# A change to a kernel

A Trainium2 kernel in Tile for eight cores. Each change is traced through the code before it is run; then its result is given, and at the end why.

## The inputs

From the reference program:

~~~python
D_MODEL = 1024
BATCH = 1
SEQ = 256
DEPTH = 1
CHUNK = 64
D_A = D_MODEL
CONV_A_WIDTH = 31
D_B = D_MODEL
CONV_B_WIDTH = 3
D_C = D_MODEL
POOL_WINDOWS = (2, 4, 8, 16)
N_POOL_GROUPS = len(POOL_WINDOWS)
GROUP_C = D_C // N_POOL_GROUPS
N_BRANCHES = 3
IN_COLS = 2 * D_A + 3 * D_B + D_C + N_BRANCHES * D_MODEL
N_EXPERTS = 16
N_EXPERT_GROUPS = 4
EXPERTS_PER_GROUP = N_EXPERTS // N_EXPERT_GROUPS
TOP_K = 2
D_EXPERT = D_MODEL // 2
LN_EPS = 1e-5
DEEPNORM_ALPHA = (2 * DEPTH) ** 0.25
DEEPNORM_BETA = (8 * DEPTH) ** -0.25
kernel_name = "hybrid_conv_pool_gated_moe_trunk"
_drawn_inputs = setup_float32
def setup_float32(seed: int = 0) -> dict:
    key = jax.random.key(0)
    ks = jax.random.split(key, 24)
    f32 = jnp.float32
    def nrm(k, shape, scale):
        return jax.random.normal(k, shape, f32) * scale
    L = DEPTH
    return {
        "x": nrm(ks[0], (BATCH, SEQ, D_MODEL), 1.0),
        "w_in": nrm(ks[1], (L, D_MODEL, IN_COLS), D_MODEL ** -0.5),
        "b_in": nrm(ks[2], (L, IN_COLS), 0.01),
        "conv_a_w": nrm(ks[3], (L, CONV_A_WIDTH, D_A), CONV_A_WIDTH ** -0.5),
        "conv_a_b": nrm(ks[4], (L, D_A), 0.01),
        "ln_a_g": 1.0 + nrm(ks[5], (L, D_A), 0.01),
        "ln_a_b": nrm(ks[6], (L, D_A), 0.01),
        "w_a_out": nrm(ks[7], (L, D_A, D_MODEL), D_A ** -0.5 * DEEPNORM_BETA),
        "conv_b_w": nrm(ks[8], (L, CONV_B_WIDTH, D_B), CONV_B_WIDTH ** -0.5),
        "w_b_out": nrm(ks[9], (L, D_B, D_MODEL), D_B ** -0.5 * DEEPNORM_BETA),
        "w_c_group": nrm(ks[10], (L, N_POOL_GROUPS, GROUP_C, GROUP_C), GROUP_C ** -0.5 * DEEPNORM_BETA),
        "c_scale": 1.0 + nrm(ks[11], (L, D_C), 0.01),
        "w_o": nrm(ks[12], (L, D_MODEL, D_MODEL), D_MODEL ** -0.5 * DEEPNORM_BETA),
        "b_o": nrm(ks[13], (L, D_MODEL), 0.01),
        "ln1_g": 1.0 + nrm(ks[14], (L, D_MODEL), 0.01),
        "ln1_b": nrm(ks[15], (L, D_MODEL), 0.01),
        "w_router": nrm(ks[16], (D_MODEL, N_EXPERTS), D_MODEL ** -0.5),
        "b_router": nrm(ks[17], (N_EXPERTS,), 0.01),
        "w_exp_gate": nrm(ks[18], (L, N_EXPERTS, D_MODEL, D_EXPERT), D_MODEL ** -0.5),
        "w_exp_up": nrm(ks[19], (L, N_EXPERTS, D_MODEL, D_EXPERT), D_MODEL ** -0.5),
        "w_exp_down": nrm(ks[20], (L, N_EXPERTS, D_EXPERT, D_MODEL), D_EXPERT ** -0.5 * DEEPNORM_BETA),
        "ln2_g": 1.0 + nrm(ks[21], (L, D_MODEL), 0.01),
        "ln2_b": nrm(ks[22], (L, D_MODEL), 0.01),
    }
def setup_float32(seed=0):
    import zlib
    import numpy as np
    out = dict(_drawn_inputs(seed))
    spreads = {}
    factors = {'b_in': 4.28,
     'conv_a_b': 4.279,
     'ln_a_g': 8.0,
     'ln_a_b': 8.0,
     'c_scale': 8.0,
     'b_o': 3.445,
     'ln1_g': 3.01,
     'ln2_g': 5.504,
     'ln2_b': 5.652}
    for name, (base, spread) in spreads.items():
        noise = np.random.default_rng([zlib.crc32(name.encode()), seed]).standard_normal(out[name].shape)
        drawn = base * np.exp(spread * noise) if base else spread * noise
        out[name] = __import__('jax').numpy.asarray(drawn.astype(out[name].dtype))
    for name, factor in factors.items():
        out[name] = (out[name] * factor).astype(out[name].dtype)
    return out
def setup_inputs():
    return {k: jnp.asarray(v).astype(jnp.bfloat16) for k, v in setup_float32(0).items()}
~~~

## The kernel

This version passes the check below. Parts that the changes do not touch are left out, as marked.

~~~python
import numpy as np
import ml_dtypes
import concourse.bass as bass
from concourse import mybir
DT = mybir.dt
BF, F16, F32, I32 = DT.bfloat16, DT.float16, DT.float32, DT.int32
ALU = mybir.AluOpType
ACT = mybir.ActivationFunctionType
AX = mybir.AxisListType
ALL = ("core_a", "core_b", "hbm")
GROUPS = [list(range(8))]
ALPHA = 2.0 ** 0.25
EPS = 1e-5
CAP = 64
FAR = 1000.0
def input_shard_spec():
    return {
        "conv_a_w": (None, None, ALL),
        "conv_a_b": (None, ALL),
        "ln_a_g": (None, ALL),
        "ln_a_b": (None, ALL),
        "w_a_out": (None, None, ALL),
# ... lines 23 to 31 left out
    }
def _pool_tables():
    t = np.arange(256)
    mats = np.zeros((4, 128, 2, 256), np.float32)
    inv = np.zeros((4, 256), np.float32)
    for g, w in enumerate((2, 4, 8, 16)):
        cnt = np.minimum(t + 1, w)
        m = ((t[:, None] <= t[None, :]) & (t[:, None] > t[None, :] - w)).astype(np.float32)
        m -= np.diag(cnt.astype(np.float32))
        mats[g] = m.reshape(2, 128, 256).transpose(1, 0, 2)
        inv[g] = 1.0 / cnt
    return mats, inv
def kernel(tc, ins, outs):
    nc = tc.nc
    V, S, P, T = nc.vector, nc.scalar, nc.gpsimd, nc.tensor
# ... lines 47 to 49 left out
    def after(inst, dep, why):
        tc.add_manual_dep(inst.ins, dep.ins.name,
                          mybir.DependencyInfo(mybir.DependencyClass.Sync, mybir.DependencyReason.DATA), reason=why)
# ... lines 53 to 68 left out
    ENG = mybir.EngineType
    with tc.sbuf_pool(name="w", bufs=1) as W, tc.sbuf_pool(name="act", bufs=1) as A, \
            tc.tile_pool(name="ps", bufs=1, space=bass.MemoryType.PSUM) as PS:
        NST = 12 + 32
        sta_in = A.tile([128, 12], F32, name="sta_in")
        sta = A.tile([128, 8, 12], F32, name="sta")
        aT_in = A.tile([128, 256], F16, name="aT_in")
        aT = A.tile([128, 8, 256], F16, name="aT")
        yb_in = A.tile([128, 256], BF, name="yb_in")
        ybT = A.tile([128, 8, 256], BF, name="ybT")
        mg_in = A.tile([128, 256], F16, name="mg_in")
        mgT = A.tile([128, 8, 256], F16, name="mgT")
        st1_in = A.tile([128, NST], F32, name="st1_in")
        st1 = A.tile([128, 8, NST], F32, name="st1")
        x1_in = A.tile([128, 2, 128], F16, name="x1_in")
        x1 = A.tile([128, 2, 8, 128], F16, name="x1")
        y_in = [A.tile([128, 2, 256], F16, name=f"y_in{q}") for q in range(4)]
        yr = [A.tile([128, 2, 256], F16, name=f"yr{q}") for q in range(4)]
        o_in = A.tile([128, 256], BF, name="o_in")
        og = [A.tile([128, 4, 256], BF, name=f"og{h}") for h in range(2)]
        slots = [(sta, sta), (aT, aT), (ybT, ybT), (mgT, mgT), (st1, st1), (x1, x1),
                 ("y0", 0), ("y1", 0), ("y2", 0), ("y3", 0), ("o0", 0), ("o1", 0)]
        shared = [sta, aT, ybT, mgT, st1, x1, *yr, *og]
        with tc.collective(replica_groups=GROUPS, shared_outs=[t[:] for t in shared], sems=len(slots)) as cc, \
                tc.manual_schedule(engines={ENG.PE, ENG.Activation, ENG.DVE, ENG.SP, ENG.Pool}):
            sem = {}
            for (k, _), sm_ in zip(slots, cc.sems):
                sem[k if isinstance(k, str) else id(k)] = sm_
            def gather(dst, src, pat="R p f -> S p R f", sizes=None):
                s_ = sem[id(dst)]
                inc = cc.remote_dma_broadcast_einops(dst[:], src[:], remote_sem=s_, repeat=pat, sizes=sizes)
                return lambda: cc.wait_inc(s_, inc, acquire=[dst[:]])
            def gatherT(dst, src):
                return gather(dst, src, "R (p o) f -> S (R p) o f", {"o": 8})
            xs = ins["x"][0]
            x_sb = A.tile([128, 2, 1024], BF, name="x_sb")
            xv = xs.rearrange("(b p) d -> p b d", p=128)
            nc.sync.dma_start(out=x_sb[:, 0, :], in_=xv[:, 0, :])
            nc.sync.dma_start(out=x_sb[:, 1, :], in_=xv[:, 1, :])
            ident = W.tile([128, 128], BF, name="ident")
            S.dma_start(out=ident[:], in_=idb_d[:, :])
            rows = W.tile([40, 128], BF, name="rows")
# ... lines 111 to 113 left out
            brow = W.tile([1, 4, 128], BF, name="brow")
            S.dma_start(out=brow[:, 0, :], in_=ins["conv_a_b"][:, :])
            rows2 = W.tile([8, 128], BF, name="rows2")
            P.dma_start(out=rows2[0:3, :], in_=ins["conv_b_w"][0])
            for i, nm in enumerate(("ln_a_g", "ln_a_b", "c_scale")):
                P.dma_start(out=rows2[3 + i:4 + i, :], in_=ins[nm][:, :])
            for i, nm in enumerate(("ln1_g", "ln1_b")):
                P.dma_start(out=rows2[6 + i:7 + i, :], in_=ins[nm][:, bass.ds(pid * 128, 128)])
            RW_A, R_BI, RW_B, R_LG, R_LB, R_CS, R_G1, R_B1 = 0, 31, 40, 43, 44, 45, 46, 47
            w_in = ins["w_in"][0]
            wt = {}
            def load_win(name, col0, ncols, off):
                t = W.tile([128, 8, ncols], BF, name="w_" + name, tag="tag_" + name)
                d = nc.sync.dma_start(out=t[:], in_=w_in[:, bass.ds(col0 + off, ncols)].rearrange("(o p) c -> p o c", p=128))
                wt[name] = t
                return d
# ... lines 130 to 136 left out
            pm = W.tile([128, 2, 256], BF, name="pm")
            nc.sync.dma_start(out=pm[:], in_=mats_d[bass.ds(grp * 128, 128), :].rearrange("p (b t) -> p b t", b=2))
            wc = W.tile([128, 2, 128], BF, name="wc")
            nc.sync.dma_start(out=wc[:], in_=ins["w_c_group"][0, 0].rearrange("(o p) c -> p o c", p=128))
            c16_sb = W.tile([128, 256], F16, name="c16_sb")
# ... lines 142 to 145 left out
            wro = W.tile([128, 16], BF, name="wro")
# ... lines 147 to 149 left out
            id16 = W.tile([128, 3, 128], F16, name="id16")
# ... lines 151 to 153 left out
            ones16 = W.tile([128, 128], F16, name="ones16")
            P.memset(ones16[:], 1.0)
            xres = A.tile([128, 2, 128], BF, name="xres")
            P.tensor_copy(xres[:], x_sb[:, :, bass.ds(pid * 128, 128)])
            ones_row = W.tile([1, 128], BF, name="ones_row")
            V.memset(ones_row[:], 1.0)
            warm = W.tile([128, 512], BF, name="warm")
            V.memset(warm[:], 0.0)
            mhalf = W.tile([128, 2], F32, name="mhalf")
            V.memset(mhalf[:], -0.5)
            onesf = W.tile([128, 128], F32, name="onesf")
            V.memset(onesf[:], 1.0)
            epsc = W.tile([128, 1], F32, name="epsc")
            V.memset(epsc[:], EPS)
            apad = A.tile([128, 288], F16, name="apad")
            V.memset(apad[:, 0:32], 0.0)
            u = A.tile([128, 260], F32, name="u")
            V.memset(u[:, 0:2], 0.0)
            dsc = W.tile([128, 8], F32, name="dsc")
            S.activation(dsc[:, 0:2], mhalf[:], ACT.Sigmoid)
            def trt(shape, dt, nm):
                return PS.tile(shape, dt, name=nm, tag="tr", bufs=2)
            def pjt(shape, nm):
                return PS.tile(shape, F32, name=nm, tag="pj", bufs=3)
            def smt(shape, nm, dt=F32):
                return PS.tile(shape, dt, name=nm, tag="sm")
            def warmup(n, dep=None):
                wps = PS.tile([128, 512], F32, name="wps", tag="conv1")
                for i in range(n):
                    m = T.matmul(wps[:], lhsT=warm[:, 0:128], rhs=warm[:], start=True, stop=True)
                    if i == 0 and dep is not None:
                        after(m, dep, "warm")
            warmup(8)
            xT = A.tile([128, 8, 256], BF, name="xT")
            for b in range(2):
# ... lines 189 to 193 left out
            vec = W.tile([128, 48], F32, name="vec")
            vec2 = W.tile([128, 8], F32, name="vec2")
            pr = smt([128, 40], "pr", BF)
            T.transpose(pr[:], rows[:], ident[0:40, 0:40])
            V.tensor_copy(vec[:, 0:40], pr[:])
            def col(i):
                return vec[:, i:i + 1] if i < 40 else vec2[:, i - 40:i - 39]
            diag = [W.tile([128, 128], BF, name=f"diag{k}") for k in range(31)]
            def build(k0, k1):
                for k in range(k0, k1):
                    if k % 3 == 2:
                        S.mul(diag[k][:], ident[:], col(RW_A + k))
                    else:
                        V.tensor_scalar(diag[k][:], ident[:], col(RW_A + k), None, op0=ALU.mult)
            build(0, 9)
            def proj(name):
                ps = pjt([128, 256], "ps_" + name)
                for o in range(8):
                    T.matmul(ps[:], lhsT=wt[name][:, o, :], rhs=xT[:, o, :], start=(o == 0), stop=(o == 7))
                return ps
            ps = proj("ag")
            sg = A.tile([128, 256], F32, name="sg")
            S.activation(sg[:], ps[:], ACT.Sigmoid, bias=col(R_BI + 1))
            build(9, 20)
            ps = proj("av")
            warmup(4)
            V.scalar_tensor_tensor(apad[:, 30:286], ps[:], col(R_BI), sg[:], op0=ALU.add, op1=ALU.mult)
            build(20, 31)
            pc = [PS.tile([128, 128], F32, name=f"pc{b}", tag=("conv0", "tr")[b], bufs=1 + b) for b in range(2)]
            for b in range(2):
                for k in range(31):
                    T.matmul(pc[b][:], lhsT=apad[:, b * 128 + k:b * 128 + k + 128], rhs=diag[k][:],
                             start=(k == 0), stop=False)
                T.matmul(pc[b][:], lhsT=ones_row[:], rhs=brow[:, 0, :], start=False, stop=True)
                bn = V.bn_stats(sta_in[:, 6 * b:6 * b + 6], pc[b][:])
            gather(sta, sta_in)()
            d = load_win("g1", 7168, 128, pid * 128)
            after(d, bn, "pace")
            load_win("g2", 8192, 128, pid * 128)
            invr = W.tile([1, 2, 256], F16, name="invr")
            nc.sync.dma_start(out=invr[:], in_=inv_d[bass.ds(grp, 1), :].rearrange("o (a t) -> o a t", a=2))
            wr = W.tile([128, 8, 16], BF, name="wr")
            g1k = W.tile([128, 2, 8], BF, name="g1k")
            brr = W.tile([1, 16], BF, name="brr")
            same_t = W.tile([128, 128], F32, name="same_t")
            sel_sb = W.tile([4, 128], BF, name="sel_sb")
            lnr = W.tile([4, 2, 256], BF, name="lnr")
            nc.sync.dma_start(out=wr[:], in_=ins["w_router"].rearrange("(p k) e -> p k e", k=8))
            for i, nm in enumerate(("ln1_g", "ln1_b")):
                nc.sync.dma_start(out=g1k[:, i, :], in_=ins[nm].rearrange("o (p k) -> (o p) k", k=8))
            nc.sync.dma_start(out=brr[:], in_=ins["b_router"][None, :])
            def late_loads():
                nc.sync.dma_start(out=same_t[:], in_=cf_d[:, :])
                nc.sync.dma_start(out=sel_sb[:], in_=sel_d[:, :])
                for i, nm in enumerate(("ln2_g", "ln2_b")):
                    nc.sync.dma_start(out=lnr[:, i, :], in_=ins[nm].rearrange("o (j c) -> (o j) c", j=4))
            def load_out(nm):
                t = W.tile([128, 8, 128], BF, name="o_" + nm)
                d = nc.sync.dma_start(out=t[:], in_=ins[nm][0].rearrange("(p o) c -> p o c", o=8))
                return t, d
            wao, _ = load_out("w_a_out")
            wbo, _ = load_out("w_b_out")
            ps = proj("xb")
            xb = A.tile([128, 256], F32, name="xb")
            S.activation(xb[:], ps[:], ACT.Identity, bias=col(R_BI + 4))
            pr2 = smt([128, 8], "pr2", BF)
            T.transpose(pr2[:], rows2[:], ident[0:8, 0:8])
# ... lines 261 to 264 left out
            def ln_coeffs(src, nm):
                mv = A.tile([128, 2, 2], F32, name=f"mv{nm}")
                agg = []
                for b in range(2):
                    agg.append(V.bn_aggr(mv[:, b, :], src[:, :, 6 * b:6 * b + 6]))
                rs = A.tile([128, 2], F32, name=f"rs{nm}")
                V.tensor_scalar(rs[:], mv[:, :, 1], EPS, None, op0=ALU.add)
                P.tensor_tensor(rs[:], rs[:], mhalf[:], op=ALU.pow)
                return mv, rs, agg[0]
            mva, rsa, _ = ln_coeffs(sta, "a")
            gbw = W.tile([128, 16], F32, name="gbw")
            P.tensor_scalar(gbw[:], wro[:], col(R_G1), None, op0=ALU.mult)
            g16 = W.tile([128, 2, 16], F16, name="g16")
# ... lines 278 to 280 left out
            xh = A.tile([128, 2, 128], F16, name="xh")
            for b in range(2):
                V.tensor_scalar(xh[:, b, :], pc[b][:], mva[:, b, 0:1], rsa[:, b:b + 1], op0=ALU.subtract, op1=ALU.mult)
                T.transpose(pta[:, b, :], xh[:, b, :], ident16)
            V.scalar_tensor_tensor(u[:, 2:258], pscc[:], col(R_BI + 3), xb[:], op0=ALU.add, op1=ALU.mult)
            sz = A.tile([128, 256], F32, name="sz")
            z = A.tile([128, 256], F32, name="z")
            ptf = pta[:].rearrange("p b t -> p (b t)")
            S.activation(sz[:], ptf, ACT.Sigmoid, bias=col(R_LB), scale=col(R_LG))
            V.tensor_scalar(z[:], ptf, col(R_LG), col(R_LB), op0=ALU.mult, op1=ALU.add)
            cv = A.tile([128, 256], F32, name="cv")
            V.tensor_scalar(cv[:], u[:, 0:256], col(RW_B), None, op0=ALU.mult)
            ao = V.tensor_tensor(aT_in[:], z[:], sz[:], op=ALU.mult)
            V.scalar_tensor_tensor(cv[:], u[:, 1:257], col(RW_B + 1), cv[:], op0=ALU.mult, op1=ALU.add)
            cu = A.tile([128, 2, 256], F16, name="cu")
            for b in range(2):
# ... lines 297 to 301 left out
            w_aT = gatherT(aT, aT_in)
            V.scalar_tensor_tensor(cv[:], u[:, 2:258], col(RW_B + 2), cv[:], op0=ALU.mult, op1=ALU.add)
            ybo = V.scalar_tensor_tensor(yb_in[:], psbb[:], col(R_BI + 2), cv[:], op0=ALU.add, op1=ALU.mult)
            w_yb = gatherT(ybT, yb_in)
            gk = W.tile([128, 2, 8, 16], F32, name="gk")
            for i in range(2):
                P.tensor_tensor(gk[:, i], wr[:], g1k[:, i, :].unsqueeze(2).broadcast_to([128, 8, 16]), op=ALU.mult)
            sow = A.tile([128, 2, 2, 32], F16, name="sow")
            P.memset(sow[:], 0.0)
            for hl in range(2):
                for b in range(2):
                    P.tensor_copy(sow[:, hl, b, 16 * b:16 * b + 16], id16[:, 1 + hl, bass.ds(pid * 16, 16)])
            yov = A.tile([128, 4, 2, 256], F16, name="yov")
            P.memset(yov[:], 0.0)
            gkr = W.tile([128, 32], F32, name="gkr")
            w_aT()
            w_yb()
            wo, d = load_out("w_o")
            after(d, ybo, "pace")
            late_loads()
            gts = []
            def gate(i):
                ps = proj(f"g{i}")
                g_ = A.tile([128, 256], F32, name=f"gt{i}")
                S.activation(g_[:], ps[:], ACT.Sigmoid, bias=col(R_BI + 6 + i))
                gts.append(g_)
            gate(0)
            V.tensor_reduce(gkr[:].rearrange("p (a e) -> p a e", a=2), gk[:].rearrange("p a k e -> p a e k"), AX.X, ALU.add)
            invb_p = smt([128, 256], "invb_p")
            for a_ in range(2):
                T.matmul(invb_p[:], lhsT=ones16[0:1, :], rhs=invr[:, a_, :], start=(a_ == 0), stop=(a_ == 1))
            invb = W.tile([128, 256], F32, name="invb")
# ... lines 334 to 336 left out
            pl = A.tile([128, 2, 256], F16, name="pl")
            for h in range(2):
# ... lines 339 to 342 left out
                V.tensor_tensor(pl[:, h, :], ps[:], invb[:], op=ALU.mult)
            S.activation(dsc[:, 2:4], gts[2][:, 0:2], ACT.Exp, scale=0.0)
            psa = pjt([128, 256], "ps_ya")
            for o in range(8):
# ... lines 347 to 350 left out
            ta = A.tile([128, 256], F32, name="ta")
            V.tensor_tensor(ta[:], psa[:], gts[0][:], op=ALU.mult)
            acc = A.tile([128, 256], F32, name="acc")
            V.scalar_tensor_tensor(acc[:], ps[:], col(R_CS), gts[2][:], op0=ALU.mult, op1=ALU.mult)
            V.tensor_tensor(acc[:], acc[:], ta[:], op=ALU.add)
            psb = pjt([128, 256], "ps_yb")
            for o in range(8):
                T.matmul(psb[:], lhsT=wbo[:, o, :], rhs=ybT[:, o, :], start=(o == 0), stop=(o == 7))
            tb = A.tile([128, 256], F32, name="tb")
            V.tensor_tensor(tb[:], psb[:], gts[1][:], op=ALU.mult)
            mgo = V.tensor_tensor(mg_in[:], acc[:], tb[:], op=ALU.add)
            gatherT(mgT, mg_in)()
            ptw = trt([128, 8, 128], BF, "ptw")
            for o in range(8):
                T.transpose(ptw[:, o, :], wo[:, o, :], ident[:])
            woT = W.tile([128, 8, 128], BF, name="woT")
            V.tensor_copy(woT[:, 0:4, :], ptw[:, 0:4, :])
            S.copy(woT[:, 4:8, :], ptw[:, 4:8, :])
            pgw = smt([128, 32], "pgw")
            T.matmul(pgw[:], lhsT=onesf[:], rhs=gkr[:], start=True, stop=True)
            pbr = pjt([128, 16], "pbr")
            T.matmul(pbr[:], lhsT=ones_row[:], rhs=brr[:], start=True, stop=True)
            lnb = W.tile([128, 2, 256], F32, name="lnb")
            pln = pjt([128, 2, 256], "pln")
            T.matmul(pln[:].rearrange("p a c -> p (a c)"), lhsT=sel_sb[:],
                     rhs=lnr[:].rearrange("p a c -> p (a c)"), start=True, stop=True)
            gb1 = W.tile([128, 2, 128], F32, name="gb1")
            pgb = pjt([128, 2, 128], "pgb")
            T.matmul(pgb[:].rearrange("p a c -> p (a c)"), lhsT=ones_row[:], rhs=brow[:, 2:4, :].rearrange("p a c -> p (a c)"),
                     start=True, stop=True)
            pwr = PS.tile([128, 8, 32], F32, name="pwr", tag="conv0")
            for o in range(8):
                T.matmul(pwr[:, o, :], lhsT=woT[:, o, :], rhs=g16[:].rearrange("p a e -> p (a e)"), start=True, stop=True)
            wrs = W.tile([128, 8, 16], F32, name="wrs")
            wrl = W.tile([128, 8, 16], F32, name="wrl")
            wrx = W.tile([128, 8, 32], BF, name="wrx")
            S.copy(wrl[:], pwr[:, :, 16:32])
            V.tensor_tensor(wrs[:], pwr[:, :, 0:16], wrl[:], op=ALU.add)
            V.tensor_copy(wrx[:, :, 0:16], wrs[:])
            V.tensor_tensor(wrx[:, :, 16:32], wrs[:], wrx[:, :, 0:16], op=ALU.subtract)
            pxr = trt([128, 3, 128], BF, "pxr")
            for b in range(2):
                T.transpose(pxr[:, b, :], xres[:, b, :], ident[:])
            T.transpose(pxr[:, 2, 0:1], brow[:, 1, :], ident[0:1, 0:1])
            boc = A.tile([128, 1], F32, name="boc")
            V.tensor_copy(boc[:], pxr[:, 2, 0:1])
            xrT = A.tile([128, 256], F32, name="xrT")
            V.tensor_scalar(xrT[:], pxr[:, 0:2, :].rearrange("p b t -> p (b t)"), ALPHA, boc[:], op0=ALU.mult, op1=ALU.add)
            S.copy(gb1[:], pgb[:])
            gw = A.tile([128, 2, 16], F32, name="gw")
            bwb = A.tile([128, 16], F32, name="bwb")
            V.tensor_copy(gw[:].rearrange("p a e -> p (a e)"), pgw[:])
            V.tensor_tensor(bwb[:], gw[:, 1, :], pbr[:], op=ALU.add)
            S.copy(lnb[:], pln[:])
            warmup(5)
            h1 = A.tile([128, 2, 128], F32, name="h1")
            lrl = A.tile([128, 2, 16], F32, name="lrl")
            lrv = st1_in[:, 12:44].rearrange("p (b e) -> p b e", b=2)
            pmr = smt([128, 2, 32], "pmr")
            for b in range(2):
                pmx = PS.tile([128, 128], F32, name=f"pmx{b}", tag=f"conv{b}")
                T.matmul(pmx[:], lhsT=ones_row[:], rhs=brow[:, 1, :], start=True, stop=False)
                for o in range(8):
                    T.matmul(pmx[:], lhsT=mgT[:, o, b * 128:(b + 1) * 128], rhs=wo[:, o, :],
                             start=False, stop=(o == 7))
                if b == 1:
                    for c in range(2):
                        T.matmul(pmr[:, c, :], lhsT=warm[:, 0:128], rhs=warm[:, 0:32], start=True, stop=False)
                        T.matmul(pmr[:, c, 0:16], lhsT=xrT[:, c * 128:(c + 1) * 128], rhs=gbw[:], start=False, stop=False, skip_group_check=True)
                        for o in range(8):
                            T.matmul(pmr[:, c, :], lhsT=mgT[:, o, c * 128:(c + 1) * 128], rhs=wrx[:, o, :],
                                     start=False, stop=(o == 7))
                V.scalar_tensor_tensor(h1[:, b, :], xres[:, b, :], ALPHA, pmx[:], op0=ALU.mult, op1=ALU.add)
                s1o = V.bn_stats(st1_in[:, 6 * b:6 * b + 6], h1[:, b, :])
            s1o = V.tensor_reduce(lrv, pmr[:].rearrange("p b (q e) -> p b e q", q=2), AX.X, ALU.add)
            gather(st1, st1_in)()
            h1g = A.tile([128, 2, 128], F32, name="h1g")
            V.tensor_tensor(h1g[:, 0, :], h1[:, 0, :], gb1[:, 0, :], op=ALU.mult)
            mvx, rsx, mvx_i = ln_coeffs(st1, "x")
            nmu = A.tile([128, 2], F32, name="nmu")
            V.tensor_scalar(nmu[:], mvx[:, :, 0], -1.0, None, op0=ALU.mult)
            l = A.tile([128, 2, 16], F32, name="l")
            V.tensor_reduce(l[:].rearrange("p b e -> p (b e)"), st1[:, :, 12:44].rearrange("p r f -> p f r"), AX.X, ALU.add)
            for b in range(2):
                V.scalar_tensor_tensor(l[:, b, :], gw[:, 0, :], nmu[:, b:b + 1], l[:, b, :], op0=ALU.mult, op1=ALU.add)
            for b in range(2):
                V.scalar_tensor_tensor(l[:, b, :], l[:, b, :], rsx[:, b:b + 1], bwb[:], op0=ALU.mult, op1=ALU.add)
            mx = A.tile([128, 2, 1], F32, name="mx")
            V.tensor_reduce(mx[:], l[:], AX.X, ALU.max)
            lt = V.tensor_tensor(l[:], l[:], mx[:].broadcast_to([128, 2, 16]), op=ALU.subtract)
            V.scalar_tensor_tensor(h1g[:, 0, :], gb1[:, 0, :], nmu[:, 0:1], h1g[:, 0, :], op0=ALU.mult, op1=ALU.add)
            xo = V.scalar_tensor_tensor(x1_in[:, 0, :], h1g[:, 0, :], rsx[:, 0:1], gb1[:, 1, :], op0=ALU.mult, op1=ALU.add)
            xp = A.tile([128, 128], F32, name="xp")
            P.tensor_scalar(xp[:], h1[:, 1, :], mvx[:, 1, 0:1], rsx[:, 1:2], op0=ALU.subtract, op1=ALU.mult)
            P.tensor_tensor(xp[:], xp[:], gb1[:, 0, :], op=ALU.mult)
            P.tensor_tensor(x1_in[:, 1, :], xp[:], gb1[:, 1, :], op=ALU.add)
            w_x1 = gather(x1, x1_in, "R p b c -> S p b R c")
            wg = [W.tile([128, 8, 512], BF, name=f"wg{e}") for e in range(2)]
            wu = [W.tile([128, 8, 512], BF, name=f"wu{e}") for e in range(2)]
            wd = [[W.tile([128, 4, 256], BF, name=f"wd{e}{q}") for q in range(4)] for e in range(2)]
# ... lines 451 to 457 left out
                for e in range(2):
                    s_ = ins["w_exp_down"][0, e].rearrange("(o p) c -> p o c", p=128)
                    chunks.append((wd[e][q][:], s_[:, :, 256 * q:256 * q + 256]))
            gates_at = {3: mgo, 8: s1o, 12: xo}
            for i, (o_, i_) in enumerate(chunks):
                d = nc.sync.dma_start(out=o_, in_=i_)
                if i in gates_at:
                    after(d, gates_at[i], "pace")
            ex = A.tile([128, 8, 2, 2], F32, name="ex")
            S.activation(ex[:].rearrange("p a b c -> p (a b c)"), l[:].rearrange("p b e -> p (b e)"), ACT.Exp)
            S.activation(dsc[:, 4:6], ex[:, 0, 0, :], ACT.Silu, scale=0.0)
            own = bass.ds(pid * 2, 2)
            exo = A.tile([128, 2, 2], F32, name="exo")
            P.tensor_copy(exo[:], ex[:].rearrange("p (b g) i j -> p b (g i j)", b=2)[:, :, own])
            hi = A.tile([128, 8, 2], F32, name="hi")
            lo = A.tile([128, 8, 2], F32, name="lo")
            V.tensor_tensor(hi[:], ex[:, :, :, 0], ex[:, :, :, 1], op=ALU.max)
            V.tensor_tensor(lo[:], ex[:, :, :, 0], ex[:, :, :, 1], op=ALU.min)
            t1 = A.tile([128, 8], F32, name="t1")
            t2 = A.tile([128, 8], F32, name="t2")
            t3 = A.tile([128, 8], F32, name="t3")
# ... lines 479 to 482 left out
            sc = A.tile([128, 2, 4], F32, name="sc")
            scf = sc[:].rearrange("p b g -> p (b g)")
            V.tensor_tensor(scf, t1[:], t2[:], op=ALU.add)
            cm = A.tile([128, 8, 4], F32, name="cm")
            V.tensor_tensor(cm[:], ex[:].rearrange("p a b c -> p a (b c)"), t2[:].unsqueeze(2).broadcast_to([128, 8, 4]), op=ALU.is_ge)
            best = A.tile([128, 2, 1], F32, name="best")
            V.tensor_reduce(best[:], sc[:], AX.X, ALU.max)
            V.tensor_tensor(sc[:], sc[:], best[:].broadcast_to([128, 2, 4]), op=ALU.is_ge)
            msk = A.tile([128, 2, 2], F16, name="msk")
# ... lines 492 to 494 left out
            cw = A.tile([128, 2, 2], F32, name="cw")
# ... lines 496 to 501 left out
            pcn = PS.tile([1, 2], F32, name="pcn", tag="conv0")
# ... lines 503 to 505 left out
            oh = A.tile([128, 4, CAP], F16, name="oh")
            V.tensor_tensor(oh[:], iota.unsqueeze(1).broadcast_to([128, 4, CAP]),
                            pps[:].rearrange("p b e -> p (b e)").unsqueeze(2).broadcast_to([128, 4, CAP]), op=ALU.is_equal)
            cnt = A.tile([1, 1], I32, name="cnt")
            V.tensor_reduce(cnt[:], pcn[:], AX.X, ALU.max)
            pos = A.tile([128, 2, 2], F32, name="pos")
            S.copy(pos[:], pps[:])
            w_x1()
            ohw = A.tile([128, 4, CAP], F16, name="ohw")
            P.tensor_tensor(ohw[:], oh[:], cw[:].rearrange("p b e -> p (b e)").unsqueeze(2).broadcast_to([128, 4, CAP]), op=ALU.mult)
            xg = A.tile([128, 8, 2 * CAP], F16, name="xg")
            for hh, (o0, n, tg, eng) in enumerate(((0, 3, "tr", S), (3, 2, "tr", V), (5, 2, "conv1", S), (7, 1, "sm", V))):
                pxg = PS.tile([128, n, 2 * CAP], F32, name="pxg", tag=tg, bufs=2 if tg == "tr" else 1)
# ... lines 519 to 524 left out
            with tc.If(nrt > CAP, preferred_fallthrough_block=False):
                cwo = A.tile([128, 2, 2], F32, name="cwo")
                far = A.tile([128, 2, 2], F32, name="far")
# ... lines 528 to 531 left out
                xa = A.tile([128, 8, 256], F16, name="xa")
# ... lines 533 to 537 left out
                with tc.For_i(0, 8) as it:
# ... lines 539 to 541 left out
                    for nm, tg, pp in (("w_exp_gate", "ag", pgo), ("w_exp_up", "av", puo)):
                        wo_ = W.tile([128, 8, 128], BF, name="wov_" + tg, tag="tag_" + tg)
# ... lines 544 to 547 left out
                    so_ = A.tile([128, 256], F32, name="so_")
                    ho = A.tile([128, 256], F16, name="ho")
                    S.activation(so_[:], pgo[:], ACT.Silu)
                    V.tensor_tensor(ho[:], so_[:], puo[:], op=ALU.mult)
                    wd_ = W.tile([128, 4, 256], BF, name="wov_d", tag="tag_xb")
                    P.dma_start(out=wd_[:], in_=ins["w_exp_down"][0, bass.ds(e_, 1), bass.ds(d_ * 128, 128), :].rearrange(
                        "e p (q c) -> p (e q) c", q=4))
                    for b in range(2):
                        for q in range(4):
                            pyo = pjt([128, 256], "pyo")
                            T.matmul(pyo[:], lhsT=ho[:, b * 128:(b + 1) * 128], rhs=wd_[:, q, :], start=True, stop=True)
                            V.scalar_tensor_tensor(yov[:, q, b, :], pyo[:], cwo[:, b, bass.ds(e_, 1)], yov[:, q, b, :],
                                                   op0=ALU.mult, op1=ALU.add)
            hT = A.tile([128, 2, 4, CAP], F16, name="hT")
            sw = A.tile([128, 2, 128], F16, name="sw")
            for e in range(2):
                pg = pjt([128, 4, CAP], "pg")
                pu = pjt([128, 4, CAP], "pu")
                for wt_, pp in ((wg[e], pg), (wu[e], pu)):
# ... lines 567 to 570 left out
                    if e == 0 and wt_ is wg[0]:
                        pow_ = smt([128, 2, 128], "pow_", F16)
                        for b in range(2):
                            T.transpose(pow_[:, b, :], ohw[:, 2 * b:2 * b + 2, :].rearrange("p e s -> p (e s)"), ident16)
                        V.tensor_copy(sw[:], pow_[:])
                sl = A.tile([128, 4, CAP], F32, name="sl", bufs=2)
                S.activation(sl[:], pg[:], ACT.Silu)
                V.tensor_tensor(hT[:, e], sl[:], pu[:], op=ALU.mult)
            S.activation(dsc[:, 6:8], hT[:, 1, 3, 0:2], ACT.Sqrt, scale=0.0)
            pz = PS.tile([128, 256], F32, name="pz", tag="conv0")
            for b in range(2):
                for hl in range(2):
                    for j in range(4):
                        T.matmul(pz[32 * j:32 * j + 32, :], lhsT=sow[:, hl, b, :],
                                 rhs=x1[:, b, 2 * j:2 * j + 2, :].rearrange("p r c -> p (r c)"),
                                 start=(b == 0 and hl == 0), stop=False, skip_group_check=True)
            ys = [A.tile([128, 256], F16, name=f"ys{q}") for q in range(4)]
            w_y = []
            evac = (S.copy, V.tensor_copy)
            for q in range(4):
                pdn = pjt([128, 256], f"pdn{q}")
                for e in range(2):
                    for d in range(4):
                        T.matmul(pdn[e * CAP:(e + 1) * CAP, :], lhsT=hT[:, e, d, :], rhs=wd[e][q][:, d, :],
                                 start=(d == 0), stop=(d == 3))
                evac[q % 2](ys[q][:], pdn[:])
                pscs = []
                for b in range(2):
                    tg = (("tr", "tr"), ("conv1", "sm"))[q % 2][b]
                    psc = PS.tile([128, 256], F32, name="psc", tag=tg, bufs={"tr": 2, "conv1": 1, "sm": 1}[tg])
                    T.matmul(psc[:], lhsT=ident16, rhs=yov[:, q, b, :], start=True, stop=False)
                    pscs.append(psc)
                for b in range(2):
                    T.matmul(pscs[b][:], lhsT=sw[:, b, :], rhs=ys[q][:], start=False, stop=True)
                    evac[b](y_in[q][:, b, :], pscs[b][:])
                inc = cc.remote_dma_broadcast_einops(
                    yr[q][:].rearrange("p b c -> p (b c)"), y_in[q][:].rearrange("p b c -> p (b c)"),
                    remote_sem=sem[f"y{q}"], rearrange="R (S p) f -> S (R p) f")
                w_y.append((sem[f"y{q}"], inc, yr[q]))
            for s_, inc, t_ in w_y:
                cc.wait_inc(s_, inc, acquire=[t_[:]])
            warmup(8)
            for j in range(4):
                for b in range(2):
                    T.matmul(pz[32 * j:32 * j + 32, :], lhsT=own_sb[:, 32 * b:32 * b + 32], rhs=yr[j][:, b, :],
                             start=False, stop=(b == 1), skip_group_check=True)
            st = A.tile([128, 6], F32, name="st")
            V.bn_stats(st[:], pz[:])
            mv = A.tile([128, 2], F32, name="mv2")
            V.bn_aggr(mv[:], st[:])
            V.scalar_tensor_tensor(mv[:, 1:2], mv[:, 0:1], mv[:, 0:1], mv[:, 1:2], op0=ALU.mult, op1=ALU.add)
            pst = smt([128, 2], "pst")
            T.matmul(pst[:], lhsT=same_t[:], rhs=mv[:], start=True, stop=True)
            nv = A.tile([128, 1], F32, name="nv")
            mm = A.tile([128, 2], F32, name="mm")
            V.tensor_copy(mm[:, 0:1], pst[:, 0:1])
            V.scalar_tensor_tensor(nv[:], mm[:, 0:1], mm[:, 0:1], pst[:, 1:2], op0=ALU.mult, op1=ALU.subtract)
            rs2 = A.tile([128, 1], F32, name="rs2")
            S.activation(rs2[:], nv[:], ACT.Sqrt, scale=-1.0, bias=epsc[:])
            on = A.tile([128, 256], F32, name="on")
            V.scalar_tensor_tensor(on[:], pz[:], mm[:, 0:1], lnb[:, 0, :], op0=ALU.subtract, op1=ALU.mult)
            rr2 = A.tile([128, 1], F32, name="rr2")
            V.reciprocal(rr2[:], rs2[:])
            V.scalar_tensor_tensor(o_in[:], on[:], rr2[:], lnb[:, 1, :], op0=ALU.mult, op1=ALU.add)
            outv = out[0].rearrange("(b p) (j c) -> p j b c", b=2, j=4)
            w_o = []
            for h in range(2):
                inc = cc.remote_dma_broadcast_einops(
                    og[h][:], o_in[64 * h:64 * h + 64, :],
                    remote_sem=sem[f"o{h}"], repeat="R (q p) c -> S (R p) q c", sizes={"q": 4})
                w_o.append(inc)
            for h in range(2):
                cc.wait_inc(sem[f"o{h}"], w_o[h], acquire=[og[h][:]])
                for b in range(2):
                    (nc.sync if b else S).dma_start(
                        out=outv[:, 2 * h:2 * h + 2, b, :],
                        in_=og[h][:].rearrange("p (j b) c -> p j b c", b=2)[:, :, b, :])
~~~

## The check

Each version is built for the chip and then run in the instruction-level simulator with its race detector on. The run must end, and the outputs must be finite and agree with the reference within bounds. A version can fail by a data race, a semaphore race, a deadlock, NaN or inf, wrong values, a read of memory that it has not written, or a refusal by the build. The simulator fills memory that was never written with NaN and refuses most reads of bytes that still belong to an earlier tile. Tile gives a tile its slot at its first write; tiles of one tag take their slots in the order in which the code first writes them, while other ready work may be reordered; a deadlock over slots is found when the kernel is built.

## Change 1, to the kernel above

~~~diff
--- before.py
+++ after.py
@@ -85,9 +85,9 @@
         y_in = [A.tile([128, 2, 256], F16, name=f"y_in{q}") for q in range(4)]
         yr = [A.tile([128, 2, 256], F16, name=f"yr{q}") for q in range(4)]
         o_in = A.tile([128, 256], BF, name="o_in")
-        og = [A.tile([128, 4, 256], BF, name=f"og{h}") for h in range(2)]
+        og = [A.tile([128, 2, 256], BF, name=f"og{j}") for j in range(4)]
         slots = [(sta, sta), (aT, aT), (ybT, ybT), (mgT, mgT), (st1, st1), (x1, x1),
-                 ("y0", 0), ("y1", 0), ("y2", 0), ("y3", 0), ("o0", 0), ("o1", 0)]
+                 ("y0", 0), ("y1", 0), ("y2", 0), ("y3", 0), ("o0", 0), ("o1", 0), ("o2", 0), ("o3", 0)]
         shared = [sta, aT, ybT, mgT, st1, x1, *yr, *og]
         with tc.collective(replica_groups=GROUPS, shared_outs=[t[:] for t in shared], sems=len(slots)) as cc, \
                 tc.manual_schedule(engines={ENG.PE, ENG.Activation, ENG.DVE, ENG.SP, ENG.Pool}):
@@ -199,6 +199,7 @@
             def col(i):
                 return vec[:, i:i + 1] if i < 40 else vec2[:, i - 40:i - 39]
             diag = [W.tile([128, 128], BF, name=f"diag{k}") for k in range(31)]
+            NPE = 23
             def build(k0, k1):
                 for k in range(k0, k1):
                     if k % 3 == 2:
@@ -218,13 +219,20 @@
             ps = proj("av")
             warmup(4)
             V.scalar_tensor_tensor(apad[:, 30:286], ps[:], col(R_BI), sg[:], op0=ALU.add, op1=ALU.mult)
-            build(20, 31)
+            build(20, NPE)
+            cp = A.tile([128, 256], F32, name="cp")
+            cp16 = A.tile([128, 256], F16, name="cp16")
+            V.tensor_scalar(cp[:], apad[:, NPE:NPE + 256], col(RW_A + NPE), None, op0=ALU.mult)
+            for k in range(NPE + 1, 31):
+                V.scalar_tensor_tensor((cp16 if k == 30 else cp)[:], apad[:, k:k + 256], col(RW_A + k), cp[:], op0=ALU.mult, op1=ALU.add)
             pc = [PS.tile([128, 128], F32, name=f"pc{b}", tag=("conv0", "tr")[b], bufs=1 + b) for b in range(2)]
             for b in range(2):
-                for k in range(31):
+                for k in range(NPE):
                     T.matmul(pc[b][:], lhsT=apad[:, b * 128 + k:b * 128 + k + 128], rhs=diag[k][:],
                              start=(k == 0), stop=False)
-                T.matmul(pc[b][:], lhsT=ones_row[:], rhs=brow[:, 0, :], start=False, stop=True)
+                T.matmul(pc[b][:], lhsT=ones_row[:], rhs=brow[:, 0, :], start=False, stop=False)
+            for b in range(2):
+                T.matmul(pc[b][:], lhsT=cp16[:, b * 128:(b + 1) * 128], rhs=ident16, start=False, stop=True)
                 bn = V.bn_stats(sta_in[:, 6 * b:6 * b + 6], pc[b][:])
             gather(sta, sta_in)()
             d = load_win("g1", 7168, 128, pid * 128)
@@ -311,13 +319,15 @@
             for hl in range(2):
                 for b in range(2):
                     P.tensor_copy(sow[:, hl, b, 16 * b:16 * b + 16], id16[:, 1 + hl, bass.ds(pid * 16, 16)])
+            wo_f = W.tile([128, 8, 160], BF, name="wo_f")
             yov = A.tile([128, 4, 2, 256], F16, name="yov")
             P.memset(yov[:], 0.0)
             gkr = W.tile([128, 32], F32, name="gkr")
+            wo, d = load_out("w_o")
+            after(d, ybo, "pace")
             w_aT()
             w_yb()
-            wo, d = load_out("w_o")
-            after(d, ybo, "pace")
+            P.tensor_copy(wo_f[:, :, 0:128], wo[:])
             late_loads()
             gts = []
             def gate(i):
@@ -383,7 +393,7 @@
                 T.matmul(pwr[:, o, :], lhsT=woT[:, o, :], rhs=g16[:].rearrange("p a e -> p (a e)"), start=True, stop=True)
             wrs = W.tile([128, 8, 16], F32, name="wrs")
             wrl = W.tile([128, 8, 16], F32, name="wrl")
-            wrx = W.tile([128, 8, 32], BF, name="wrx")
+            wrx = wo_f[:, :, 128:160]
             S.copy(wrl[:], pwr[:, :, 16:32])
             V.tensor_tensor(wrs[:], pwr[:, :, 0:16], wrl[:], op=ALU.add)
             V.tensor_copy(wrx[:, :, 0:16], wrs[:])
@@ -406,23 +416,18 @@
             h1 = A.tile([128, 2, 128], F32, name="h1")
             lrl = A.tile([128, 2, 16], F32, name="lrl")
             lrv = st1_in[:, 12:44].rearrange("p (b e) -> p b e", b=2)
-            pmr = smt([128, 2, 32], "pmr")
-            for b in range(2):
-                pmx = PS.tile([128, 128], F32, name=f"pmx{b}", tag=f"conv{b}")
-                T.matmul(pmx[:], lhsT=ones_row[:], rhs=brow[:, 1, :], start=True, stop=False)
+            for b in range(2):
+                pmx = PS.tile([128, 160], F32, name=f"pmx{b}", tag=f"conv{b}")
                 for o in range(8):
-                    T.matmul(pmx[:], lhsT=mgT[:, o, b * 128:(b + 1) * 128], rhs=wo[:, o, :],
-                             start=False, stop=(o == 7))
-                if b == 1:
-                    for c in range(2):
-                        T.matmul(pmr[:, c, :], lhsT=warm[:, 0:128], rhs=warm[:, 0:32], start=True, stop=False)
-                        T.matmul(pmr[:, c, 0:16], lhsT=xrT[:, c * 128:(c + 1) * 128], rhs=gbw[:], start=False, stop=False, skip_group_check=True)
-                        for o in range(8):
-                            T.matmul(pmr[:, c, :], lhsT=mgT[:, o, c * 128:(c + 1) * 128], rhs=wrx[:, o, :],
-                                     start=False, stop=(o == 7))
-                V.scalar_tensor_tensor(h1[:, b, :], xres[:, b, :], ALPHA, pmx[:], op0=ALU.mult, op1=ALU.add)
+                    if o == 1:
+                        T.matmul(pmx[:, 0:128], lhsT=ones_row[:], rhs=brow[:, 1, :], start=False, stop=False, skip_group_check=True)
+                    if o == 7:
+                        T.matmul(pmx[:, 128:144], lhsT=xrT[:, b * 128:(b + 1) * 128], rhs=gbw[:], start=False, stop=False, skip_group_check=True)
+                    T.matmul(pmx[:], lhsT=mgT[:, o, b * 128:(b + 1) * 128], rhs=wo_f[:, o, :],
+                             start=(o == 0), stop=(o == 7))
+                V.scalar_tensor_tensor(h1[:, b, :], xres[:, b, :], ALPHA, pmx[:, 0:128], op0=ALU.mult, op1=ALU.add)
+                V.tensor_reduce(lrv[:, b, :], pmx[:, 128:160].rearrange("p (q e) -> p e q", q=2), AX.X, ALU.add)
                 s1o = V.bn_stats(st1_in[:, 6 * b:6 * b + 6], h1[:, b, :])
-            s1o = V.tensor_reduce(lrv, pmr[:].rearrange("p b (q e) -> p b e q", q=2), AX.X, ALU.add)
             gather(st1, st1_in)()
             h1g = A.tile([128, 2, 128], F32, name="h1g")
             V.tensor_tensor(h1g[:, 0, :], h1[:, 0, :], gb1[:, 0, :], op=ALU.mult)
@@ -458,7 +463,7 @@
                 for e in range(2):
                     s_ = ins["w_exp_down"][0, e].rearrange("(o p) c -> p o c", p=128)
                     chunks.append((wd[e][q][:], s_[:, :, 256 * q:256 * q + 256]))
-            gates_at = {3: mgo, 8: s1o, 12: xo}
+            gates_at = {3: mgo, 7: s1o, 12: xo}
             for i, (o_, i_) in enumerate(chunks):
                 d = nc.sync.dma_start(out=o_, in_=i_)
                 if i in gates_at:
@@ -587,13 +592,14 @@
             ys = [A.tile([128, 256], F16, name=f"ys{q}") for q in range(4)]
             w_y = []
             evac = (S.copy, V.tensor_copy)
-            for q in range(4):
+            def down(q):
                 pdn = pjt([128, 256], f"pdn{q}")
                 for e in range(2):
                     for d in range(4):
                         T.matmul(pdn[e * CAP:(e + 1) * CAP, :], lhsT=hT[:, e, d, :], rhs=wd[e][q][:, d, :],
                                  start=(d == 0), stop=(d == 3))
                 evac[q % 2](ys[q][:], pdn[:])
+            def scatter(q):
                 pscs = []
                 for b in range(2):
                     tg = (("tr", "tr"), ("conv1", "sm"))[q % 2][b]
@@ -607,10 +613,16 @@
                     yr[q][:].rearrange("p b c -> p (b c)"), y_in[q][:].rearrange("p b c -> p (b c)"),
                     remote_sem=sem[f"y{q}"], rearrange="R (S p) f -> S (R p) f")
                 w_y.append((sem[f"y{q}"], inc, yr[q]))
+            down(0)
+            for q in range(1, 4):
+                down(q)
+                scatter(q - 1)
+            scatter(3)
             for s_, inc, t_ in w_y:
                 cc.wait_inc(s_, inc, acquire=[t_[:]])
-            warmup(8)
             for j in range(4):
+                if j == 3:
+                    warmup(4)
                 for b in range(2):
                     T.matmul(pz[32 * j:32 * j + 32, :], lhsT=own_sb[:, 32 * b:32 * b + 32], rhs=yr[j][:, b, :],
                              start=False, stop=(b == 1), skip_group_check=True)
@@ -622,8 +634,7 @@
             pst = smt([128, 2], "pst")
             T.matmul(pst[:], lhsT=same_t[:], rhs=mv[:], start=True, stop=True)
             nv = A.tile([128, 1], F32, name="nv")
-            mm = A.tile([128, 2], F32, name="mm")
-            V.tensor_copy(mm[:, 0:1], pst[:, 0:1])
+            mm = pst
             V.scalar_tensor_tensor(nv[:], mm[:, 0:1], mm[:, 0:1], pst[:, 1:2], op0=ALU.mult, op1=ALU.subtract)
             rs2 = A.tile([128, 1], F32, name="rs2")
             S.activation(rs2[:], nv[:], ACT.Sqrt, scale=-1.0, bias=epsc[:])
@@ -634,14 +645,11 @@
             V.scalar_tensor_tensor(o_in[:], on[:], rr2[:], lnb[:, 1, :], op0=ALU.mult, op1=ALU.add)
             outv = out[0].rearrange("(b p) (j c) -> p j b c", b=2, j=4)
             w_o = []
-            for h in range(2):
+            for j in range(4):
                 inc = cc.remote_dma_broadcast_einops(
-                    og[h][:], o_in[64 * h:64 * h + 64, :],
-                    remote_sem=sem[f"o{h}"], repeat="R (q p) c -> S (R p) q c", sizes={"q": 4})
+                    og[j][:], o_in[32 * j:32 * j + 32, :],
+                    remote_sem=sem[f"o{j}"], repeat="R (q p) c -> S (R p) q c", sizes={"q": 2})
                 w_o.append(inc)
-            for h in range(2):
-                cc.wait_inc(sem[f"o{h}"], w_o[h], acquire=[og[h][:]])
-                for b in range(2):
-                    (nc.sync if b else S).dma_start(
-                        out=outv[:, 2 * h:2 * h + 2, b, :],
-                        in_=og[h][:].rearrange("p (j b) c -> p j b c", b=2)[:, :, b, :])
+            for j in range(4):
+                cc.wait_inc(sem[f"o{j}"], w_o[j], acquire=[og[j][:]])
+                (S if j % 2 else nc.sync).dma_start(out=outv[:, j], in_=og[j][:])
~~~

### Trace

1. The hunks, in order.
   - `og`: two [128,4,256] tiles become four [128,2,256] tiles; `slots` grows from 12 to 14.
   - Conv A: taps 23..30 move from PE to DVE through new `cp` (F32) and `cp16` (F16). Both `pc` groups are closed later by a matmul with `ident16`.
   - `wo_f` [128,8,160] is new, filled by Pool from `wo`; the `wo` load moves ahead of `w_aT()` and `w_yb()`.
   - `wrx` becomes columns 128:160 of `wo_f`.
   - `pmx` becomes [128,160] in conv0/conv1; `pmr` (tag sm) is gone; `lrv` is reduced per b.
   - `gates_at` moves from 8 to 7.
   - The down loop is split into `down` and `scatter`, skewed by one.
   - `warmup(8)` becomes `warmup(4)` at j == 3.
   - `mm = pst`: a PSUM tile replaces an SBUF copy.
   - Output: four broadcasts of 32 rows on semaphores o0..o3.

2. Semaphores. `slots` counts 6+4+4 = 14, and `sems=len(slots)` follows it. The loop uses `sem[f"o{j}"]` for j = 0..3, one increment and one wait per key. No key is shared, so no foreign increment can meet a wait.

3. Are all DVE taps covered and aligned? `cp` starts with `apad[:, 23:279]`; k=24 reads 24:280; k=30 reads 30:286 and writes `cp16`. The row has 288 columns, of which 0:32 were zeroed and 30:286 written. The PE does k = 0..22, with `build(20, NPE)` making diag 20, 21 and 22. Tiles diag23..30 are neither written nor read. `col(RW_A + k)` reads vec columns 23..30, filled by `V.tensor_copy(vec[:, 0:40], pr[:])`. Eight taps plus 23 make 31.

4. Is the closing matmul right? `lhsT=cp16[:, b*128:...]` is [channel, time] and the identity gives [time, channel], as `pc` holds. Both operands are F16. `ident16` is set in omitted lines; the later `T.transpose(pta..., ident16)` uses the same name. pc0 and pc1 stay open together, but under tags conv0 and tr, so in separate banks; neither start clears the other's bits. PE waits for `cp16`, and DVE needs only `apad` and `vec` to make it, with `bn_stats` queued after. No cycle.

5. `wo_f`. Columns 0:128 come from `P.tensor_copy(wo_f[:, :, 0:128], wo[:])`; columns 128:144 and 144:160 from the two `wrx` writes on DVE. All are written before the first `rhs=wo_f[:, o, :]`. The `wo` DMA waits for `ybo`, a DVE instruction that needs neither gather wait, so the earlier position makes no circle. `woT` still transposes `wo`.

6. Do the bias and router sums survive in `pmx`? A row of 160 F32 is 640 bytes, inside one 2 KiB bank. At o=0, `start=True` over all 160 columns overwrites and sets the bits. At o=1, `brow` adds to 0:128 with its bits set. At o=7, `xrT`×`gbw` adds to 128:144, then the last wide matmul stops. The Trainium skill's PSUM page says that a matmul without first_mm adds where the bit is set, so every term lands once. The old zero-start through `warm` is not needed.

7. `lrv[:, b, :]` takes [128,16,2] reduced to [128,16] in F32, both halves before `gather(st1, st1_in)()`. In each trip the reduce precedes `bn_stats` on DVE, so the new `s1o` (b=1) is the last write of `st1_in`. Chunk 7 pacing on it only holds SP; no producer of `s1o` needs a later chunk.

8. Skewed loop: down0, down1, scatter0, down2, scatter1, down3, scatter2, scatter3. `pdn` has three pj slots; the fourth needs pdn0 evacuated by `S.copy` into ys0, queued long before. scatter0 takes tr,tr; scatter1 conv1,sm; scatter2 reuses tr after the y_in copies of q=0; scatter3 reuses conv1 and sm after q=1. On PE, `sw` and `ys[0]` precede scatter0's closing matmul. `w_y` keeps the order 0..3. At j=3, `warmup(4)` takes conv1 after psc of q=3 is copied out. Nothing waits on a later item.

9. Output layout. Rows 32j+16q+p with q=2 go to partition 16R+p, slot q, which is token 16R+p of block b=q. `outv[:, j]` is [p, b, c], the shape of `og[j]`. The former `(j b)` split had the same row order, and each element is written once.

10. `mm = pst`. The first reader is now `V.scalar_tensor_tensor(nv[:], mm[:, 0:1], mm[:, 0:1], pst[:, 1:2], op0=ALU.mult, op1=ALU.subtract)`. Its first tensor input, its pointer scalar and its second tensor input all lie in PSUM. Is that legal? The Trainium skill's PSUM page allows a VectorE instruction at most one tensor input from PSUM, pointer scalars not counted, and says that a second is read as zeros without an error. The scalar is exempt; in0 and in1 are two. The removed `V.tensor_copy(mm[:, 0:1], pst[:, 0:1])` was what kept in0 in SBUF. The router code still does this for the same purpose: `S.copy(wrl[:], pwr[:, :, 16:32])` precedes the sum with `pwr`.

11. What follows if the instruction runs by that rule? `nv` becomes mean² − 0, and `ACT.Sqrt` with scale −1.0 takes 1e-5 − mean². Any token whose mean exceeds about 0.003 in size gives a negative argument, hence NaN. If the build enforces the operand rule, it refuses before any run. The later `on` line has `pz` as its only PSUM tensor, with `mm` as pointer scalar and `lnb` in SBUF; that one is legal.

12. Space: `cp` 1024 + `cp16` 512 + `wo_f` 2560 − `wrx` 512 bytes is small growth, and the total cannot be formed from the printed lines.

13. Weighing. Taps, accumulation, skew, semaphores and layout all close. One fault stands on every schedule: two PSUM tensor inputs in the `nv` instruction. An operand that the hardware rule forbids is most likely stopped at the build; NaN from the square root is the next possibility, and a simulator that reads both inputs would let the version pass. Refusal is forecast.

Verdict before the run: the build refuses it (chance of passing: 30 in 100).

### Result

The version was refused by the build.

~~~text
ValueError: I-1215: both tensor inputs of this Vector instruction are in PSUM, and the engine takes the second as zeros. Copy one of them to SBUF first
I-1215 was traced at kernel.py:702
~~~

## Trying a fix

Step 10 found this fault. Message I-1215 names both tensor inputs of one Vector instruction in PSUM: in the `nv` line, `mm[:, 0:1]` as first input and `pst[:, 1:2]` as second, since `mm = pst`. Restoring the SBUF copy of the mean leaves one. No other changed line pairs two.

~~~diff
--- before.py
+++ after.py
@@ -635,5 +635,6 @@
             T.matmul(pst[:], lhsT=same_t[:], rhs=mv[:], start=True, stop=True)
             nv = A.tile([128, 1], F32, name="nv")
-            mm = pst
+            mm = A.tile([128, 2], F32, name="mm")
+            V.tensor_copy(mm[:, 0:1], pst[:, 0:1])
             V.scalar_tensor_tensor(nv[:], mm[:, 0:1], mm[:, 0:1], pst[:, 1:2], op0=ALU.mult, op1=ALU.subtract)
             rs2 = A.tile([128, 1], F32, name="rs2")
~~~

The `nv` line again has its first input and its scalar in SBUF and only `pst[:, 1:2]` in PSUM, as in the passing version; `on` keeps `pz` as its sole PSUM tensor. The 8-byte row of `mm` was there before. What remains is a fault that the refusal hid: the space of `wo_f`, `cp` and `cp16`, the two open `pc` groups, or the skewed PSUM slots. The trace closes the last two, so passing is likelier than not. Chance of passing: 77 in 100.

The patched version passed the check.

The run confirms that the refusal is gone and that the check finds no fault behind it: the hunks kept from change 1 passed together, though no run tested one alone, and the patched version was not run on a chip. The patch cures the fault, since the Vector instruction again has one tensor input in PSUM. It gives up one small part of the change, the removal of the mean's copy.

## Why change 1 failed

The deciding rule is on the Trainium skill's PSUM page: a VectorE instruction may take at most one tensor input from PSUM, pointer scalars not counted, and a second is read as zeros with no error. The build enforces it. Before the change, `V.tensor_copy(mm[:, 0:1], pst[:, 0:1])` kept the mean in SBUF, so the `nv` instruction had a single tensor input from PSUM.

On a chip. The build refuses this version, so no program exists and nothing reaches a chip.

The trace in hindsight. The forecast was right, and by the real cause. Step 10 decided it by sorting the three operands into tensor, pointer scalar and tensor. The result settles step 13's doubt over whether the rule is enforced: the build enforces it, so step 11's NaN path was not run. Steps 2 to 9 close the other hunks, and the patched version, which keeps those hunks, passed. Step 4 rested on left-out lines for `ident16`, and step 12 left the space total open; the pass agrees with both.

To carry over. When a change puts an operand in PSUM, for example by removing a PSUM-to-SBUF copy and letting the old name stand for the PSUM tile, recheck every VectorE instruction that reads that operand: count its tensor inputs in PSUM, leaving pointer scalars out, and allow at most one.
